# A change to a kernel

A Trainium2 kernel in raw Bass. Each change is traced through the code before it is run; then its result is given, and at the end why.

## The inputs

From the reference program:

~~~python
D_MODEL = 1024
BATCH = 1
SEQ = 256
DEPTH = 2
HEAD_DIM = 64
BLOCK = 128
LRU_WIDTH = D_MODEL // 2
LRU_BLOCKS = 8
LRU_BLOCK = LRU_WIDTH // LRU_BLOCKS
CONV_WIDTH = 4
LRU_C = 8.0
FOX_HEADS = (D_MODEL // 2) // HEAD_DIM
DIL_HEADS = (D_MODEL // 2) // HEAD_DIM
DIL_PATTERN = ((128, 1), (512, 4), (2048, 16))
SWA_Q_HEADS = (D_MODEL // 2) // HEAD_DIM
SWA_KV_HEADS = 2
SWA_WINDOW = 128
MEM_LEN = 256
XA_HEADS = 4
XA_HEAD_DIM = D_MODEL // XA_HEADS
D_FF = 4 * D_MODEL
ROPE_THETA = 10000.0
EPS = 1e-6
N_EVEN = (DEPTH + 1) // 2
N_ODD = DEPTH // 2
FOX_W = FOX_HEADS * HEAD_DIM
DIL_W = DIL_HEADS * HEAD_DIM
SWA_QW = SWA_Q_HEADS * HEAD_DIM
SWA_KW = SWA_KV_HEADS * HEAD_DIM
AB_IN = 2 * LRU_WIDTH + 3 * FOX_W + FOX_HEADS
AB_MIX = LRU_WIDTH + FOX_W
CD_IN = 3 * DIL_W + SWA_QW + 2 * SWA_KW
CD_MIX = DIL_W + SWA_QW
DEPTH_2 = 1
GRID_W = 64
N_Q_HEADS = 8
N_KV_HEADS = 2
ATTN_WIDTH = N_Q_HEADS * HEAD_DIM
KV_WIDTH = N_KV_HEADS * HEAD_DIM
Q_BLOCK = 128
DN_HEADS = 8
def setup_inputs(seed=0):
    out = dict(first_inputs(seed))
    for name, value in second_inputs(seed + 1).items():
        if name != "x":
            out[name + "_2"] = value
    return out
def setup_inputs(seed=0):
    import zlib
    import numpy as np
    out = dict(_drawn_inputs(seed))
    spreads = {}
    factors = {'lru_b_a': 8.0,
     'lru_b_i': 3.425,
     'cd_sink': 8.0,
     'xa_norm': 3.073,
     'b_ada_2': 5.005,
     'norm1_w_2': 3.358,
     'q_norm_w_2': 8.0,
     'k_norm_w_2': 8.0,
     'dn_norm_w_2': 7.719,
     'norm2_w_2': 3.332}
    for name, (base, spread) in spreads.items():
        noise = np.random.default_rng([zlib.crc32(name.encode()), seed]).standard_normal(out[name].shape)
        drawn = base * np.exp(spread * noise) if base else spread * noise
        out[name] = __import__('jax').numpy.asarray(drawn.astype(out[name].dtype))
    for name, factor in factors.items():
        out[name] = (out[name] * factor).astype(out[name].dtype)
    return out
~~~

## The kernel

This version passes the check below. Parts that the changes do not touch are left out, as marked.

~~~python
import math
from contextlib import ExitStack
import numpy as np
import concourse.bass as bass
from concourse import mybir
F32 = mybir.dt.float32
ALU = mybir.AluOpType
ACT = mybir.ActivationFunctionType
AX = mybir.AxisListType
P = 128
S = 256
D = 1024
DC = D // P
TT = S // P
# ... lines 15 to 23 left out
SLOTS = 6
# ... lines 25 to 103 left out
    for layer in range(2):
# ... lines 105 to 133 left out
def program(nc, a, out, plan):
    ctx = ExitStack()
    with ctx:
        def sb(name, n):
            return ctx.enter_context(nc.sbuf_tensor(name, [P, n], F32))
        def sem(name):
            return ctx.enter_context(nc.semaphore(name))
# ... lines 141 to 143 left out
        arena, lru_w_, rtp = sb("arena", 13104), sb("lru_w", 1024), sb("root_pairs", 1024)
        more, rt, rs, sml = sb("more", 1280), sb("root", S), sb("rstd", S), sb("sml", 760)
        pb = ctx.enter_context(nc.psum_tensor("pb", [P, 8, 512], F32))
        def view(t, at, *shape):
            v = t[:, at:at + math.prod(shape)]
            if len(shape) == 2:
                return v.rearrange("p (a b) -> p a b", a=shape[0])
            if len(shape) == 3:
                return v.rearrange("p (a b c) -> p a b c", a=shape[0], b=shape[1])
            return v
# ... lines 154 to 164 left out
        qT, kT, vt, yT = (view(arena, 2048 * i, *((2, 1024) if i == 2 else (DC, S))) for i in range(4))
        pr2, pr, pT = view(arena, 8192, 4, 2, S), view(arena, 9216, 2, 2, S), view(arena, 10240, 2, 512)
        sq, epsm = view(arena, 8192, DC, S), view(more, 1152, P)
        up, uc = view(side, 0, 4, 259), view(side, 1040, 4, S)
        gt = view(arena, 6144, 4, S)
        lru_w = view(lru_w_, 0, 8, P)
        l_r, l_i, l_a = view(side, 0, 4, S), view(arena, 8192, 4, S), view(arena, 9216, 4, S)
        l_g = view(lru_w_, 0, 4, S)
        fz = [arena[0:8, 1024 + S * i:1024 + S * (i + 1)] for i in range(4)]
        fy = [arena[0:8, 3072 + S * i:3072 + S * (i + 1)] for i in range(4)]
        cc = view(arena, 3072 + 3 * S, S)
        zr, ra, rb = view(arena, 6144, 14, S), view(arena, 9728, 2, S), view(arena, 10240, 2, S)
        hid, hrelu = view(arena, 0, FC, S), view(arena, 10240, 2, 512)
# ... lines 178 to 183 stand in the diff
        tA, tB = view(arena, 7168, 4, S), view(arena, 8192, 4, S)
        cth, dzt = view(arena, 5120, 4, S), view(more, 0, 4, S)
        gq, gk, gv = view(side, 0, 4, S), view(arena, 3072, 2, S), view(arena, 3584, 2, P)
        ra2, rb2 = view(arena, 4096, 2, S), view(arena, 4608, 2, S)
        gaT, d_o = view(side, 1024, 4, S), view(side, 0, 4, S)
        ktok, vtok = view(arena, 9216, 2, 512), view(arena, 10240, 2, 512)
        sqk, gsq, gksq = view(arena, 7168, DC, S), view(lru_w_, 0, 4, S), view(rtp, 0, 2, S)
        s_A, s_L, s_R, s_tmp = arena[:, 7168:8192], arena[:, 8192:9216], arena[:, 11312:12336], arena[:, 3840:4096]
        s_RT = s_A
        Tc, T64 = view(arena, 12336, 16, NB), view(arena, 5120, 16, 2 * NB)
        Xc, X6c = view(rtp, 0, 16, NB), view(lru_w_, 0, 16, 2 * NB)
        d_qg, d_kg = view(cons, LATE, 8, P), view(cons, LATE + 1024, 8, P)
        d_kd, d_S = view(arena, 4096, 2, 8, HD), view(arena, 11312, 2, 8, HD)
        d_vf, d_vs, d_v2 = view(more, 0, 2, 8, HD), view(arena, 7168, 2, 8, HD), view(arena, 8192, 2, 8, HD)
        osq = view(arena, 8192, 4, S)
        dnT = view(arena, 3072, 4, S)
        h2t, xe = (lru_w_, rtp), (view(hTt, 0, 4, 512), view(arena, 8192, 4, 512))
        rw = [more[0:NE, S * i:S * (i + 1)] for i in range(4)]
        Ph, Pq = view(arena, 10240, 2, 512), view(side, 1024, 2, 2 * P)
        tg, hg = view(side, 0, 2, S), view(side, 512, 2, S)
        hgT, yq, PGq = view(side, 1536, 2, 2, P), view(arena, 11264, 2, S), view(arena, 11776, 2, S)
# ... lines 205 to 218 left out
        top8, warm, eps2, gg, spare = small(8), small(1), small(1), small(8), small(4)
        units = [(a["w_dense"][u], *size) for u, size in enumerate(plan[0])]
        ada_units = plan[1]
        GATES_AT = plan[2]
# ... lines 223 to 225 left out
        slot_of = [u % SLOTS for u in range(GATES_AT)] + [R0, R1, R0, R1, R0, R1, LSLOT, R0]
        d_LT, d_AT, d_TT = (view(ring, i * UNIT, 2, 16, P) for i in (LSLOT, ASLOT, TSLOT))
        def last_in(slot, u):
            before = [v for v in range(u) if slot_of[v] == slot]
            return before[-1] if before else None
        def slot_at(i):
            return (ring, i * UNIT) if i < SLOTS else ((arena, 4096), (arena, 0))[i - SLOTS]
        def slot_ap(u):
            w, nr, ncol = units[u]
            t, at = slot_at(slot_of[u])
            if u >= NDENSE:
                return t[:, at:at + UNIT]
            return t[:, at:at + (nr // P) * ncol].rearrange("p (c n) -> p c n", n=ncol)
        ESLOT = [ASLOT, TSLOT, SLOTS, R1, SLOTS + 1, LSLOT, R0, GSLOT]
        for e in range(NE):
            for j in range(NU):
                units.append((a["w_experts"][NU * e + j], D, 512))
                slot_of.append(ESLOT[(NU * e + j) % len(ESLOT)])
        nth = [slot_of[:u + 1].count(slot_of[u]) for u in range(len(units))]
        sga, sgd = view(ring, GSLOT * UNIT, DC, S), view(ring, GSLOT * UNIT + DC * S, DC, S)
        loaded = [sem(f"slot_loaded{i}") for i in range(SLOTS + 2)]
        filled = [sem(f"bank_filled{i}") for i in range(8)]
        freed = [sem(f"bank_freed{i}") for i in range(8)]
# ... lines 249 to 254 stand in the diff
        mn_ready = sem("mem_normed")
        pads, uc_ready, gin_ready, gth_ready = sem("pads_zeroed"), sem("u_convolved"), sem("gelu_inner"), sem("gelu_tanh")
        hb_ready, ly_ready, la_ready = sem("half_biases"), sem("lru_exponent"), sem("lru_decay")
        lw_ready, lx_ready, lru_out = sem("lru_ratio"), sem("lru_root"), sem("lru_out")
        sp_abs, sp_exp, f_ready = sem("softplus_abs"), sem("softplus_exp"), sem("forget_cumulated")
        rot_ready = sem("rotated")
        mx_ready, p_ready, pn_ready, pt_ready = sem("row_max"), sem("probs_raw"), sem("probs_scaled"), sem("probs_turned")
        hid_ready = sem("mlp_squared")
        c_tanh, c_ready, ada_ready = sem("c_tanh"), sem("c_silu"), sem("modulation_rows_summed")
        cin_ready, cv_ready, cvt_ready, cvs_ready = sem("conv_in"), sem("convolved"), sem("conv_tanh"), sem("conv_silu")
        l2_sq, l2_ready = sem("head_squares"), sem("head_normed")
        ba_th, g_ready, gc_ready, gx_ready = sem("beta_tanh"), sem("log_decay"), sem("cumulated"), sem("decay_rate")
        dd_ready, dec_ready, er_ready = sem("decay_diff"), sem("decay_exp"), sem("decay_row_exp")
        kg_ready, kd_ready, ekd_ready, ekx_ready = sem("decayed_kq"), sem("decayed_k_rows"), sem("tile_decay"), sem("tile_exp")
        dn_ready, dzt_ready = sem("delta_gated"), sem("dz_tanh")
        mg_ready = sem("merged")
        rt_mx, rt_e, aff_ready = sem("router_max"), sem("router_exp"), sem("affinity")
        sel_ready, P_ready, PG_ready = sem("selection"), sem("one_hot"), sem("one_hot_gated")
        eth_ready, eg_ready, hg_ready = sem("expert_tanh"), sem("expert_gate"), sem("expert_hidden")
        fin_out = sem("result_chunks")
        dve_step, act_step = sem("dve_step"), sem("act_step")
        blocks_out, blocks_in, inv_out = sem("blocks_stored"), sem("blocks_loaded"), sem("inverses_stored")
        tc_in, tt_in, t64_in = sem("small_inverses_loaded"), sem("diagonals_loaded"), sem("wide_inverses_loaded")
        one_ready, tt_zero, t64_zero, solved = sem("identity"), sem("diagonals_zeroed"), sem("wide_zeroed"), sem("solved")
        inv_ready, s_zero = sem("head_roots_inverted"), sem("states_zeroed")
        blk_d, inv_d, invT_d = (nc.dram_tensor(name, (P, NB * NB), F32).ap() for name in ("blocks", "inverses", "inverses_turned"))
        block = ctx.enter_context(nc.Block())
        fillings = {}
        marks = [0] * 8
        taken = [0] * 8
        unit_read = {}
        STAGES = [("fox", 8), ("xa0", 4), ("dil", 8), ("swa", 8), ("xa1", 4), ("gqa", 8)]
        HEADS = dict(STAGES)
        FIRST_HEAD = {}
        for _s, _h in STAGES:
            FIRST_HEAD[_s] = sum(HEADS[s] for s in FIRST_HEAD)
        CAUSAL = {"fox": "m_fox", "dil": "m_dil", "swa": "m_swa"}
        FOX = [("fox", p) for p in range(4)]
        CD = [(stage, p) for stage in ("dil", "swa") for p in range(4)]
        WIDE = ("xa0", "xa1")
        FINISHED = (0, 1, 2, 3, 6, 7, 4, 5)
# ... lines 296 to 302 stand in the diff
        SUMMED = ("mem", "xa0", "mlp0", "cd", "xa1", "mlp1", "final")
        FOLDED = ("mlp0", "cd", "mlp1")
        def raw(k):
            return (lru_w_, rtp)[k // 4][:, S * (k % 4):S * (k % 4) + S]
        PAIRS = [gq[:, 0:2, :], gq[:, 2:4, :], gk]
        QROOT, QINV = rtp[0:16, 512:768], rtp[0:16, 768:1024]
        def at_n(h):
            return 8 * (h % 2) + 2 * (h // 2)
        def rows_of(g, n=NB):
            return slice(n * g, n * g + n)
        def copied(eng, *names):
            for name in names:
                b, _, use = fillings[name]
                eng.wait_ge(freed[b], use)
        def outs(stage):
            step = 1 if stage in WIDE else 2
            return [f"o{FIRST_HEAD[stage] + h}" for h in range(0, HEADS[stage], step)]
# ... lines 320 to 326 left out
        def _(pe):
            at, bank, hs = [0], [0], [0]
            def fill(name, b=None):
                if b is None:
                    b = bank[0]
                    bank[0] = (b + 1) % 4
                if taken[b]:
                    pe.wait_ge(freed[b], taken[b])
                taken[b] += 1
                fillings[name] = (b, None, taken[b])
                return pb[:, b, :]
            def mark(ins, name, complete=True, u=None):
                b, _, use = fillings[name]
                marks[b] += 1
                ins.then_inc(filled[b], 1)
                if complete:
                    fillings[name] = (b, marks[b], use)
                if u is not None:
                    unit_read[u] = (b, marks[b])
            def take():
# ... lines 347 to 350 left out
                pe.wait_ge(loaded[slot_of[u]], 16 * nth[u])
                return slot_ap(u), u
            def mm(o, l, r, st, sp):
                return nc.tensor.matmul(o, l, r, start=st, stop=sp)
            def chunk_wait(signal):
                base = hs[0]
                hs[0] += 8
                return lambda k: pe.wait_ge(signal, base + k + 1)
            def columns(tag, rhs, kc=DC, ready=None, middle=None, banks=(None, None), order=None):
                w, u = take()
                nt = w.shape[2] // P
                for b in range(0, nt, 2):
                    ps = fill(f"{tag}{b // 2}", banks[b // 2])
                    for j in range(2):
                        for i, k in enumerate(order or range(kc)):
# ... lines 366 to 372 left out
            def raw_columns(tag, norm_tag):
                base = 8 * FOLDED.index(norm_tag)
                columns(tag, raw, ready=lambda i: pe.wait_ge(raw_ready, base + i + 1), middle=norm_tag,
# ... lines 376 to 380 left out
            def rows(tag, lhs, w, u, c0, n):
                for t in range(TT):
                    ps = fill(f"{tag}{t}")
                    for k in range(DC):
                        last = mm(ps[:, 0:n], (lhs(k) if callable(lhs) else lhs[:, k, :])[:, t * P:(t + 1) * P], w[:, k, c0:c0 + n],
                                  k == 0, k == DC - 1)
                    mark(last, f"{tag}{t}", u=u if t == TT - 1 else None)
# ... lines 388 to 400 left out
            def gates(n, part, parts, b=None):
                if part == 0:
# ... lines 403 to 406 left out
                for m in range(2 * DC * part // parts, 2 * DC * (part + 1) // parts):
# ... lines 408 to 410 left out
                if part == parts - 1:
                    mark(last, f"sg{n // 2}_{n % 2}", u=u if n % 2 else None)
            proj = {}
            def open_projection(tag):
                proj["w"] = [take(), take()]
                proj["tag"] = tag
                proj["banks"] = [fill(f"{tag}{b // 2}_{b % 2}", b) for b in range(4)]
            def project(k, half_=None, first=False, final=False):
                for c in range(DC) if half_ is None else range(4 * half_, 4 * half_ + 4):
                    w, u = proj["w"][c // 4]
                    last = nc.tensor.matmul(proj["banks"][c // 2][:, (c % 2) * S:(c % 2 + 1) * S],
                                            w[:, k, (c % 4) * P:(c % 4 + 1) * P], yT[:, k, :],
                                            start=first and c % 2 == 0, stop=final, skip_group_check=True)
                    if final and c % 2:
                        mark(last, f"{proj['tag']}{c // 4}_{c % 4 // 2}", u=u if c % 4 == 3 else None)
            def between_fox(h, part):
                if h < 4:
                    if part == 0:
                        pe.wait_ge(lru_out, h + 1)
                    project(h, part, first=h == 0)
                elif h < 6:
                    copied(pe, f"o{2 * (h - 4)}")
                    project(h, part)
                elif h + part == 7:
                    copied(pe, "o4")
                    project(6, h - 6)
            def between_cd(g, part):
                if g >= 2 and (g + part) % 2 == 1:
                    c = (g - 2) // 2
                    copied(pe, f"o{FIRST_HEAD['dil'] + 2 * c}")
                    project(c, 1 - part, first=c == 0)
            def between_cross(stage, h, part):
                if h and (h > 1 or part):
                    k = 2 * (h - 1) - 1 + part
                    copied(pe, f"o{FIRST_HEAD[stage] + k // 2}")
                    project(k, first=k == 0)
            def paired(items, ready, between):
                def scores(item):
                    stage, p = item
                    if p == 0:
                        ready[stage]()
                    ps = [fill(f"s{first(item) + e}", 4 + e) for e in range(2)]
                    last = [None, None]
                    for qb in range(2):
                        nk = P if qb == 0 else S
                        for e in range(2):
                            q = qT[half(e), p if stage != "swa" else 4 + p, qb * P:(qb + 1) * P]
                            k = kT[half(e), p if stage != "swa" else 4 + p // 2, 0:nk]
                            last[e] = mm(ps[e][:, qb * S:qb * S + nk], q, k, True, stage != "fox")
                        if stage == "fox":
# ... lines 461 to 475 left out
                def weigh(item):
                    stage, p = item
                    n = first(item)
                    copied(pe, f"t{n}", f"t{n + 1}")
                    at_ = [512 + HD * (p // 2) if stage == "swa" else HD * (2 * p + e) for e in range(2)]
                    ps = fill(f"early{n}", 6)
                    for e in range(2):
                        last = mm(ps[half(e), 384:512], vt[:, 0, at_[e]:at_[e] + HD], pT[:, e, 0:P], True, True)
                    mark(last, f"early{n}")
                    ps = fill(f"o{n}", 7)
                    for kb in range(2):
                        for e in range(2):
                            last = mm(ps[half(e), 384:512], vt[:, kb, at_[e]:at_[e] + HD],
# ... lines 489 to 491 left out
                for i, item in enumerate(items):
# ... lines 493 to 500 left out
            def attention(stage, ready, between=None):
                h0, heads, wide = FIRST_HEAD[stage], HEADS[stage], stage in WIDE
# ... lines 503 to 507 left out
                def values(h, kb):
                    if wide:
                        return [vt[:, kb, 256 * h + P * j:256 * h + P * (j + 1)] for j in range(2)]
                    return [gv[:, kb, HD * (h // 4):HD * (h // 4) + HD]]
                def scores(h):
                    n = h0 + h
                    ps = fill(f"s{n}", 4 + n % 2)
                    for qb in range(2):
                        ops = operands(h)
                        for j, (q, k) in enumerate(ops):
# ... lines 518 to 529 left out
                def weigh(h):
# ... lines 531 to 535 left out
                    for j in range(2 if wide else 1):
                        o = ps[:, j * S:(j + 1) * S] if wide else ps[half(h), 0:S]
                        mm(o, values(h, 0)[j], pT[:, n % 2, 0:S], True, False)
                        last = mm(o, values(h, 1)[j], pT[:, n % 2, S:2 * S], False, True)
# ... lines 540 to 544 left out
                for h in range(heads):
                    if stage == "gqa" and h < 6:
# ... lines 547 to 552 left out
                    if stage == "gqa" and h < 6:
# ... lines 554 to 569 left out
            def turn_gates(e):
                pe.wait_ge(PG_ready, e + 1)
                ps = fill(f"pg{e}", 2)
                for t in range(TT):
# ... lines 574 to 593 left out
            def combine(e):
                copied(pe, f"dn{e}", f"pg{e}")
                for c in range(2):
                    for q in range(4):
                        last = nc.tensor.matmul(pb[:, 4 + q, c * S:(c + 1) * S], yq[quad(q), e % 2, c * P:(c + 1) * P],
                                                PGq[quad(q), e % 2, :], start=e == 0 and c == 0, stop=e == NE - 1,
                                                skip_group_check=True)
# ... lines 601 to 623 left out
            rows("ab_v", hT, w, u, 0, 512)
            def fox_ready():
                copied(pe, *(f"ab_{t}{i}" for t in "qkv" for i in range(2)))
                pe.wait_ge(f_ready, 1)
            open_projection("abo")
            paired(FOX, {"fox": fox_ready}, between_fox)
            norm_of_sum("mem", hT, 4)
            copied(pe, "o6")
            project(7, final=True)
            def cross(layer):
                columns(f"xk{layer}_0_", raw, ready=lambda k: pe.wait_ge(mn_ready, 9 * layer + k + 1), banks=(5, 6))
                norm_of_sum(f"xa{layer}")
# ... lines 636 to 650 stand in the diff
                project(7, final=True)
            def modulation(i):
                pe.wait_ge(ada_ready, i + 1)
                ps = fill(f"ada{i}", 4)
                for f in range(4):
                    last = mm(ps[:, f:f + 1], ada_acc[:, i % 4, f * P:(f + 1) * P], ones[:, 0:1], True, True)
                mark(last, f"ada{i}")
            def mlp(layer):
                raw_columns(f"up{layer}_0_", f"mlp{layer}")
                ready = chunk_wait(h_ready)
# ... lines 661 to 665 left out
                for i in range(8):
# ... lines 667 to 670 left out
                    down_unit[layer, i] = u
                    h = hid[:, 8 * g:8 * g + 8, :]
                    rows_ = {"11": lambda k: h[:, k, TOK[0]], "12": lambda k: h[:, 4 + k, TOK[0]], "22": lambda k: h[:, 4 + k, TOK[1]]}
                    rows_ |= {f"s{j + 1}": lambda k, j=j: hsum[j][:, k, :] for j in range(4)}
                    cols_ = {"11": lambda k: w[:, k, FEAT[0]], "21": lambda k: w[:, 4 + k, FEAT[0]], "22": lambda k: w[:, 4 + k, FEAT[1]],
                             "t1": lambda k: wsum[0][:, k, :], "t2": lambda k: wsum[1][:, k, :], "t3": lambda k: w[:, k, FEAT[1]],
                             "t4": wide_sum}
                    step = 8 * (8 * layer + i)
                    products = (((0, 0), "11", "11", 0), ((3, 1), "12", "21", 0), ((1, 1), "s1", "t1", 2),
                                ((2, 0), "s2", "t2", 4), ((1, 0), "22", "t4", 5), ((2, 1), "s3", "t3", 7), ((3, 0), "s4", "22", 8))
                    order = (0, 2, 3, 4, 5, 6, 1) if g == 3 else range(7)
                    for n in order:
# ... lines 683 to 685 left out
                        for k in range(4):
                            if side_ == 0 and n < 2 and k % 2 == 0:
                                pe.wait_ge(hid_ready, 16 * layer + 4 * g + 2 * n + k // 2 + 1)
                            last = nc.tensor.matmul(pq[j[0]][:, FEAT[j[1]]], rows_[l](k), cols_[r](k),
                                                    start=g == 0 and k == 0 and n < 4, stop=g == 3 and k == 3,
                                                    skip_group_check=True)
                        if n >= 2 or g == 3:
                            mark(last, f"pq{layer}_{side_}_{j[0]}", g == 3, u if n == order[-1] else None)
                            product_done[layer, i, n] = (pq_bank := fillings[f"pq{layer}_{side_}_{j[0]}"][0], marks[pq_bank])
                    if i == 0:
                        modulation(6 * layer + 5)
                    if i in (5, 7):
                        for f in (2, 3, 0, 1):
                            ps = fill(f"dn{layer}_{i // 4 - (i == 5)}_{f}", f)
                            for t in range(TT):
                                pe.wait_ge(q_ready, 8 * layer + 4 * (i == 7) + (4, 1, 3, 2)[2 * (f // 2) + t])
                                last = nc.tensor.transpose(ps[:, TOK[t]], quarters[2 * t + f // 2][:, (f % 2) * P:(f % 2 + 1) * P], ident)
# ... lines 703 to 716 left out
            rows("cd_vc", hT, w, u, 0, 512)
# ... lines 718 to 722 left out
            rows("cd_vd", hT, w, u, 2 * P, P)
# ... lines 724 to 736 left out
            sums = [fill("norm_final"), fill("norm_n1")]
            pe.wait_ge(sum_ready, SUMMED.index("final") + 1)
            mm(sums[0][:, 0:S], ones, sq[:, 0, :], True, False)
            mm(sums[1][:, 0:S], ones, raw(0), True, False)
            mm(sums[1][:, 0:S], epsm, sq[:, 0, :], False, False)
            pe.wait_ge(norm_sq, 8 * NORMS.index("final") + 16)
            mm(sums[1][:, 0:S], ones, raw(FINISHED[7]), False, False)
            mark(mm(sums[1][:, 0:S], epsm, sq[:, FINISHED[7], :], False, True), "norm_n1")
            mark(mm(sums[0][:, 0:S], ones, sq[:, FINISHED[7], :], False, True), "norm_final")
            ready = chunk_wait(h_ready)
            ps = fill("ba")
            for t in range(TT):
# ... lines 749 to 758 left out
            for t in range(TT):
# ... lines 760 to 763 left out
            def head_sums(tag, chunks, b=None):
                ps = fill(f"{tag}_sum", b)
                for i, (c, sq_, count) in enumerate(chunks):
# ... lines 767 to 784 left out
            rows("av", hT, w, u, 2 * P, P)
            def triangle(h):
                r, c = half(h), h // 2
                ps = fill(f"kk{h}", 4 + 2 * (h % 2))
                for t in range(TT):
# ... lines 790 to 794 left out
                for d in range(2):
                    for t in range(TT):
# ... lines 797 to 801 left out
            for i, tag in enumerate(("dv", "dz")):
# ... lines 803 to 824 left out
            attention("gqa", gqa_ready)
            pe.wait_ge(cvs_ready, 3)
            for i in range(2):
                for t in range(TT):
# ... lines 829 to 833 left out
            def one(b, rows_, at, n, l, r):
                return mm(pb[rows_, b, at:at + n], l, r, True, True)
# ... lines 836 to 890 left out
            copied(pe, *(f"tok{i}{t}" for i in range(2) for t in range(TT)))
# ... lines 892 to 919 left out
            for b in range(2):
                ps = [fill(f"do{e}{b}", (0, 6)[e] + b) for e in range(2)]
                for c in (2 * b, 2 * b + 1):
                    for t in range(TT):
# ... lines 924 to 958 left out
            for k in range(DC):
                ready(k)
                for t in range(TT):
                    last = nc.tensor.matmul(ps[:, 16 * t:16 * t + 16], hT[:, k, t * P:(t + 1) * P], w_rt[:, k, :],
                                            start=k == 0 and t == 0, stop=k == DC - 1, skip_group_check=True)
            mark(last, "router")
            for t in range(TT):
# ... lines 966 to 972 left out
            for t in range(TT):
# ... lines 974 to 977 left out
            for t in range(TT):
# ... lines 979 to 982 left out
            def gather(g, i, b=None):
                ps = fill(f"xe{g}{i}", b)
                for c in range(4):
                    for t in range(TT):
# ... lines 987 to 1003 left out
        def full(eng, name):
            b, m, _ = fillings[name]
            eng.wait_ge(filled[b], m)
            return pb[:, b, :], freed[b]
# ... lines 1008 to 1012 left out
        def _(sp):
# ... lines 1014 to 1038 left out
            for u in range(len(units)):
                w, nr, ncol = units[u]
                t, at = slot_at(slot_of[u])
                if u == 2:
                    sp.dma_start(lru_w_[:, :], a["lru_w"]).then_inc(lru_w_in, 16)
                    sp.dma_start(cons[:, EARLY:NCON], a["cons"][:, EARLY:NCON]).then_inc(late_in, 16)
                before = NDENSE - 1 if u == NDENSE + len(ESLOT) - 1 else last_in(slot_of[u], u)
# ... lines 1046 to 1055 left out
                elif before is not None:
                    b, m = unit_read[before]
                    sp.wait_ge(filled[b], m)
                n = nr // P * ncol
                sp.dma_start(t[:, at:at + n], w[:, 0:n]).then_inc(loaded[slot_of[u]], 16)
# ... lines 1061 to 1070 left out
        def _(pool):
# ... lines 1072 to 1074 left out
            pool.wait_ge(mn_ready, 9)
            for c in range(DC):
                nc.gpsimd.tensor_scalar(raw(c), memT[:, c, :], col("mem_norm1", c), None, ALU.mult).then_inc(mn_ready, 1)
# ... lines 1078 to 1082 left out
            pool.wait_ge(filled[b], m)
# ... lines 1084 to 1111 left out
        def _(act):
            def fn(o, i, f, **kw):
                return nc.scalar.activation(o, i, f, **kw)
            steps = [0]
            def link(ins):
                steps[0] += 1
                ins.then_inc(act_step, 1)
                act.wait_ge(act_step, steps[0])
            def copy(name, dst, src=lambda ps: ps, scale=1.0):
                ps, free = full(act, name)
                fn(dst, src(ps), ACT.Copy, scale=scale).then_inc(free, 1)
            def squares(src, names=None, signal=None, base=0, dst=sq):
                for c in range(DC):
                    if names is not None:
                        copied(act, names[c])
                    if signal is not None:
                        act.wait_ge(signal, base + c + 1)
# ... lines 1129 to 1151 left out
            def paired(items, out_of, more_=None):
                def exps(item):
                    stage, p = item
                    for e in range(2):
# ... lines 1156 to 1160 left out
                        if stage == "swa":
# ... lines 1162 to 1167 left out
                for i, item in enumerate(items):
# ... lines 1169 to 1175 left out
            def attention(stage, out_of):
                h0, heads, wide = FIRST_HEAD[stage], HEADS[stage], stage in WIDE
                def exps(h):
                    n = h0 + h
                    e = n % 2
                    act.wait_ge(mx_ready, n + 1)
                    ps, free = full(act, f"s{n}")
                    for qb in range(2):
                        ins = fn(pr[:, e, qb, :], pairs(ps)[:, qb, :], ACT.Exp, bias=nmx[:, e, qb:qb + 1],
                                 accum_out=den[:, e, qb:qb + 1])
                    ins.then_inc(free, 1)
                exps(0)
                for h in range(heads):
                    if h + 1 < heads:
                        exps(h + 1)
                    copy(f"t{h0 + h}", pT[:, (h0 + h) % 2, :])
                    if wide:
                        copy(f"o{h0 + h}", yT[:, 2 * h:2 * h + 2, :], pairs)
                    elif h % 2:
                        copy(f"o{h0 + h - 1}", out_of(h // 2), lambda ps: ps[:, 0:S])
                    if stage == "gqa" and h in (1, 3, 5):
                        gates(3 + h // 2)
# ... lines 1198 to 1231 left out
            for t in range(TT):
                copy(f"ab_v{t}", vt[:, t, 0:512])
# ... lines 1234 to 1237 left out
                    fn(hT[:, c:c + 4, :], memT[:, c:c + 4, :], ACT.Square).then_inc(norm_sq, 4)
            paired(FOX, lambda c: yT[:, 4 + c, :], mem_squares)
            def cross(layer, added):
                if layer == 0:
                    root("mem")
                pair_squares(added)
                for j in range(2):
                    copy(f"xk{layer}_0_{j}", kT[:, 2 * j:2 * j + 2, :], pairs)
                root(f"xa{layer}")
# ... lines 1247 to 1254 stand in the diff
            def mlp(layer):
                pair_squares(f"xo{layer}_")
                root(f"mlp{layer}")
                for n in range(16):
                    copied(act, f"up{layer}_{n // 2}_{n % 2}")
                    fn(hid[:, 2 * n:2 * n + 2, :], pairs(hrelu[:, n % 2, :]), ACT.Square).then_inc(hid_ready, 1)
                for i in range(2):
                    if i:
                        copied(act, *(f"dn{layer}_0_{f}" for f in range(4)))
                    b, m = product_done[layer, 4 * i + 3, 0]
                    act.wait_ge(filled[b], m)
                    ps = pb[:, b, :]
                    fn(quarters[0], ps[:, FEAT[0]], ACT.Copy).then_inc(q_copied, 1)
                    for c in FINISHED[4 * i:4 * i + 4]:
# ... lines 1269 to 1271 left out
                        else:
                            fn(sq[:, c, :], xT[:, c, :], ACT.Square)
                            fn(raw(c), xT[:, c, :], ACT.Square, scale=col("final_norm", c)).then_inc(norm_sq, 2)
# ... lines 1275 to 1279 left out
            for t in range(TT):
                copy(f"cd_vc{t}", vt[:, t, 0:512])
# ... lines 1282 to 1285 left out
            for t in range(TT):
                copy(f"cd_vd{t}", vt[:, t, 512:640], lambda ps: ps[:, 0:P])
# ... lines 1288 to 1293 left out
            fn(raw(1), ps[:, 0:S], ACT.Sqrt, scale=1.0 / D, bias=eps).then_inc(free, 1)
# ... lines 1295 to 1333 left out
            for t in range(TT):
# ... lines 1335 to 1355 left out
            attention("gqa", lambda c: gaT[:, c, :])
            for t in range(TT):
                copy(f"tok0{t}", ktok[:, t, :])
            for t in range(TT):
# ... lines 1360 to 1391 left out
            for t in range(TT):
# ... lines 1393 to 1395 left out
            for t in range(TT):
# ... lines 1397 to 1409 left out
        def _(dve):
            V = nc.vector
            steps = [0]
            def link(ins):
                steps[0] += 1
                ins.then_inc(dve_step, 1)
                dve.wait_ge(dve_step, steps[0])
# ... lines 1417 to 1431 left out
            def add(tag, gain=None):
                for i in range(4):
# ... lines 1434 to 1436 left out
                    if gain is not None:
                        copied(dve, name)
                        for c in (2 * i, 2 * i + 1):
                            V.tensor_scalar(raw(c), xT[:, c, :], gain(c), None, ALU.mult).then_inc(raw_ready, 1)
            def sum_pairs(tag):
                base = 8 * NORMS.index(tag)
                for i in range(1, 4):
                    dve.wait_ge(norm_sq, base + 2 * i + 2)
# ... lines 1445 to 1458 left out
            def paired(items, more_=None):
                for item in items:
                    stage, p = item
                    for e in range(2):
                        n = first(item) + e
                        ps, free = full(dve, f"s{n}")
                        for qb in range(2):
                            nk = P if qb == 0 else S
                            start = col("sink", 2 * p + e) if stage == "swa" else NEG
                            ins = V.tensor_tensor_reduce(
                                out=pr2[:, n % 4, qb, 0:nk], in0=ps[:, qb * S:qb * S + nk],
                                in1=con(CAUSAL[stage], 2, S)[:, qb, 0:nk],
# ... lines 1471 to 1474 left out
                    for e in range(2):
# ... lines 1476 to 1478 left out
                        if stage == "swa":
# ... lines 1480 to 1487 left out
            def attention(stage, between=None):
                h0, heads = FIRST_HEAD[stage], HEADS[stage]
                def row_max(h):
                    n = h0 + h
                    ps, free = full(dve, f"s{n}")
                    V.tensor_reduce(nmx[:, n % 2, :], pairs(ps), AX.X, ALU.max, negate=True).then_inc(mx_ready, 1)
                def scale(h):
                    n = h0 + h
                    e = n % 2
                    copied(dve, f"s{n}")
                    link(V.reciprocal(den[:, e, :], den[:, e, :]))
                    for qb in range(2):
                        ins = V.tensor_scalar(pr[:, e, qb, :], pr[:, e, qb, :], den[:, e, qb:qb + 1], None, ALU.mult)
                    ins.then_inc(pn_ready, 1)
                row_max(0)
                for h in range(heads):
                    if h + 1 < heads:
                        row_max(h + 1)
                    scale(h)
                    if between is not None:
                        between(h)
# ... lines 1509 to 1566 left out
                link(V.tensor_tensor(hT[:, 0:4, :], hT[:, 0:4, :], hT[:, 4:8, :], ALU.add))
                link(V.tensor_tensor(hT[:, 0:2, :], hT[:, 0:2, :], hT[:, 2:4, :], ALU.add))
                V.tensor_tensor(hT[:, 0, :], hT[:, 0, :], hT[:, 1, :], ALU.add).then_inc(sum_ready, 1)
            paired(FOX, sum_memory)
            invert("mem")
            for c in range(DC):
                V.scalar_tensor_tensor(raw(c), memT[:, c, :], col("mem_norm0", c), rs[:, :], ALU.mult, ALU.mult).then_inc(mn_ready, 1)
            add("abo")
            dve.wait_ge(mn_ready, 8)
            V.tensor_tensor(memT, memT, by_rstd(DC), ALU.mult).then_inc(mn_ready, 1)
# ... lines 1577 to 1584 stand in the diff
                if k == 0:
                    if i == 0:
                        dve.wait_ge(c_ready, 1)
                    dve.wait_ge(loaded[slot_of[u]], 16 * nth[u])
                    link(V.tensor_scalar(acc, w, csil[:, 0:1], None, ALU.mult))
                    return
                ins = V.scalar_tensor_tensor(acc, w, csil[:, k:k + 1], acc, ALU.mult, ALU.add)
                if k < DC - 1:
                    link(ins)
# ... lines 1594 to 1598 left out
            def mlp(layer, gain=None):
# ... lines 1600 to 1629 left out
                for at, c in enumerate(FINISHED):
# ... lines 1631 to 1636 left out
                    if gain is not None:
                        copied(dve, name)
                        V.tensor_scalar(raw(c), xT[:, c, :], gain(c), None, ALU.mult).then_inc(raw_ready, 1)
# ... lines 1640 to 1643 left out
            def prepare(layer, i):
                u, g = down_unit[layer, i], i % 4
                w, h = slot_ap(u), hid[:, 8 * g:8 * g + 8, :]
                step = 8 * (8 * layer + i)
                def used(n):
                    if i:
                        b, m = product_done[layer, i - 1, n]
                        dve.wait_ge(filled[b], m)
# ... lines 1652 to 1657 left out
                dve.wait_ge(loaded[slot_of[u]], 16 * nth[u])
                w11, w12, w21, w22 = (w[:, HALF[a_], FEAT[b_]] for a_ in range(2) for b_ in range(2))
                h11, h12, h21, h22 = (h[:, HALF[b_], TOK[a_]] for a_ in range(2) for b_ in range(2))
                used(2)
                combine(wsum[0], w12, w11, ALU.subtract)
                combine(hsum[0], h21, h22, ALU.add)
                used(3)
                dve.wait_ge(ws_ready, step + 2)
                combine(wsum[1], w22, wsum[0], ALU.subtract)
                combine(hsum[1], hsum[0], h11, ALU.subtract)
                used(4)
                dve.wait_ge(ws_ready, step + 4)
                combine(wsum[2], wsum[1][:, 0:3, :], w21[:, 0:3, :], ALU.subtract, False)
                combine(wide_sum(3), wsum[1][:, 3, :], w21[:, 3, :], ALU.subtract)
                used(5)
                combine(hsum[2], h11, h21, ALU.subtract)
                combine(w12, w22, w12, ALU.subtract)
                used(6)
                combine(hsum[3], h12, hsum[1], ALU.subtract)
            def collect(layer, i):
                banks = [fillings[f"pq{layer}_{i}_{j}"][0] for j in range(4)]
                ps = [pb[:, b, :] for b in banks]
                def product(n):
                    b, m = product_done[layer, 4 * i + 3, n]
                    dve.wait_ge(filled[b], m)
                c11, c12, c21, c22 = quarters
                dve.wait_ge(q_copied, 2 * layer + i + 1)
                product(5)
                link(V.tensor_tensor(c12, c11, ps[2][:, FEAT[0]], ALU.add))
                link(V.tensor_tensor(c22, c12, ps[2][:, FEAT[1]], ALU.add))
                link(V.tensor_tensor(c12, c12, ps[1][:, FEAT[1]], ALU.add))
                V.tensor_tensor(c21, c22, ps[1][:, FEAT[0]], ALU.subtract).then_inc(q_ready, 1)
                V.tensor_tensor(c22, c22, ps[1][:, FEAT[1]], ALU.add).then_inc(q_ready, 1)
                product(1)
                V.tensor_tensor(c12, c12, ps[3][:, FEAT[0]], ALU.add).then_inc(q_ready, 1)
                V.tensor_tensor(c11, c11, ps[3][:, FEAT[1]], ALU.add).then_inc(q_ready, 1)
                for j, b in enumerate(banks):
                    V.memset(spare[:, j:j + 1], 0.0).then_inc(freed[b], 1)
            def add_both(at):
                c = FINISHED[at]
                dve.wait_ge(norm_sq, 8 * NORMS.index("final") + 2 * at + 2)
                for first_, other in ((sq[:, 0, :], sq[:, c, :]), (raw(0), raw(c))):
# ... lines 1700 to 1744 left out
            link(V.reciprocal(rs[:, :], raw(1)))
# ... lines 1746 to 1765 left out
            for t in range(TT):
# ... lines 1767 to 1778 left out
            for t in range(TT):
# ... lines 1780 to 1789 left out
            V.tensor_tensor(ekd, sp_a[0], gct, ALU.subtract).then_inc(ekd_ready, 1)
# ... lines 1791 to 1795 left out
            def differences(h):
                ps, _ = full(dve, f"gr{h}")
                for j in range(4):
                    d, t = j // 2, j % 2
                    ins = V.scalar_tensor_tensor(d_LT[:, d, at_n(h) + t, :], ps[:, j * P:(j + 1) * P],
                                                 gct[:, t, 8 * d + h:8 * d + h + 1], neg[:, d, :], ALU.subtract, ALU.add)
# ... lines 1802 to 1838 left out
            def substitute(j):
# ... lines 1840 to 1843 left out
                link(V.tensor_tensor(result[:, j + 1:NB, 0:w], result[:, j + 1:NB, 0:w], tmp, ALU.subtract))
# ... lines 1845 to 1854 left out
            attention("gqa", solve)
# ... lines 1856 to 1948 left out
            def gated(e):
                V.tensor_tensor(Pq[:, e % 2, :].rearrange("p (t q r) -> p t q r", t=TT, q=4),
                                Ph[:, :, e * CAP:(e + 1) * CAP].unsqueeze(2).broadcast_to([P, TT, 4, CAP]),
                                aff[:, :, e:e + 1].unsqueeze(3).broadcast_to([P, TT, 4, CAP]), ALU.mult).then_inc(PG_ready, 1)
# ... lines 1953 to 1974 left out
def kernel(**inputs):
# ... lines 1976 to 2019 left out
    weights = {name: a[name][0] for name in ("ab_w_in", "ab_w_out", "cd_w_in", "cd_w_out", "w_ada_2", "w_in_2",
# ... lines 2021 to 2026 left out
    for u, (w, r0, nr, c0, ncol) in enumerate(units):
        part = w[r0:r0 + nr, c0:c0 + ncol].reshape(nr // P, P, ncol).transpose(1, 0, 2)
# ... lines 2029 to 2037 left out
~~~

## The check

Each version is built for the chip and then run in the instruction-level simulator with its race detector on. The run must end, and the outputs must be finite and agree with the reference within bounds. A version can fail by a data race, a semaphore race, a deadlock, NaN or inf, wrong values, a read of memory that it has not written, or a refusal by the build. The simulator fills memory that was never written with NaN and refuses most reads of bytes that still belong to an earlier tile.

## Change 1, to the kernel above

~~~diff
--- before.py
+++ after.py
@@ -178,6 +178,8 @@
         ada_acc = view(arena, 8192, 4, 512)
         wsum = [view(arena, 10240, 4, S), view(arena, 11264, 4, S), view(arena, 12288, 3, S)]
         hsum = [view(hTt, 512 * i, 4, P) for i in range(4)]
+        vw = [view(arena, 6144, 4, S), view(arena, 7168, 4, S), view(arena, 10240, 4, S)]
+        vh = [view(arena, 11264 + 512 * i, 4, P) for i in range(3)] + [view(more, 0, 4, P)]
         quarters = [more[:, S * i:S * (i + 1)] for i in range(4)]
         cv, cp = view(arena, 0, 12, S), view(arena, 8192, 12, 260)
         dz = view(arena, 6144, 4, S)
@@ -249,6 +251,7 @@
         small_in, late_in, lru_w_in = sem("small_loaded"), sem("constants_loaded"), sem("lru_w_loaded")
         x_in, mem_in, out_sent = sem("x_loaded"), sem("mem_loaded"), sem("out_sent")
         hs_ready = sem("h_scaled")
+        vw_ready, vh_ready, vp_ready, v_ready = sem("value_weights_summed"), sem("memory_summed"), sem("value_copied"), sem("values")
         ws_ready, q_copied, q_ready = sem("weights_and_rows_summed"), sem("first_product_copied"), sem("quarters")
         norm_sq, h_ready = sem("norm_squares"), sem("h_ready")
         sum_ready, raw_ready = sem("squares_summed"), sem("raw_rows")
@@ -296,7 +299,7 @@
         HALF = (slice(0, 4), slice(4, 8))
         TOK = (slice(0, P), slice(P, S))
         FEAT = (slice(0, S), slice(S, 2 * S))
-        product_done, down_unit = {}, {}
+        product_done, down_unit, value_unit = {}, {}, {}
         def wide_sum(k):
             return wsum[2][:, k, :] if k < 3 else rs[:, :]
         NORMS = ("ab", "mem", "xa0", "mlp0", "cd", "xa1", "mlp1", "final", "n1", "n2")
@@ -636,15 +639,37 @@
                 columns(f"xk{layer}_1_", raw)
                 for i in range(2):
                     w, u = take()
-                    rows(f"xv{layer}_{i}_", raw, w, u, 0, 512)
+                    value_unit[layer, i] = u
+                    n_ = 2 * layer + i
+                    pv = [fill(f"pv{layer}_{i}_{j}", j if i else 4 + j) for j in range(4)]
+                    m = [view(t, 0, 4, S) for t in (lru_w_, rtp)]
+                    rows_ = {"11": lambda k: m[0][:, k, TOK[0]], "12": lambda k: m[1][:, k, TOK[0]], "22": lambda k: m[1][:, k, TOK[1]]}
+                    rows_ |= {f"s{j + 1}": lambda k, j=j: vh[j][:, k, :] for j in range(4)}
+                    cols_ = {"11": lambda k: w[:, k, FEAT[0]], "21": lambda k: w[:, 4 + k, FEAT[0]], "22": lambda k: w[:, 4 + k, FEAT[1]],
+                             "t3": lambda k: w[:, k, FEAT[1]]}
+                    cols_ |= {t: lambda k, j=j: vw[j][:, k, :] for j, t in enumerate(("t1", "t2", "t4"))}
+                    for n, (j, l, r, sums, weights) in enumerate((((0, 0), "11", "11", 0, 0), ((3, 1), "12", "21", 0, 0),
+                                                                  ((1, 1), "s1", "t1", 1, 1), ((2, 0), "s2", "t2", 2, 2),
+                                                                  ((1, 0), "22", "t4", 0, 3), ((2, 1), "s3", "t3", 3, 4),
+                                                                  ((3, 0), "s4", "22", 4, 0))):
+                        if sums:
+                            pe.wait_ge(vh_ready, 4 * layer + sums)
+                        if weights:
+                            pe.wait_ge(vw_ready, 4 * n_ + weights)
+                        for k in range(4):
+                            last = nc.tensor.matmul(pv[j[0]][:, FEAT[j[1]]], rows_[l](k), cols_[r](k),
+                                                    start=k == 0 and n < 4, stop=k == 3, skip_group_check=True)
+                        mark(last, f"pv{layer}_{i}_{j[0]}", True, u if n == 6 else None)
+                        product_done["value", layer, i, n] = (pv_bank := fillings[f"pv{layer}_{i}_{j[0]}"][0], marks[pv_bank])
                 ready = chunk_wait(h_ready)
                 columns(f"xq{layer}_0_", hT, ready=ready)
                 columns(f"xq{layer}_1_", hT)
                 open_projection(f"xo{layer}_")
                 stage = f"xa{layer}"
-                attention(stage, lambda: copied(
-                    pe, *(f"x{t}{layer}_{i}_{j}" for t in "qkv" for i in range(2) for j in range(2))),
-                    lambda h, part: between_cross(stage, h, part))
+                def all_copied():
+                    pe.wait_ge(v_ready, 8 * (layer + 1))
+                    copied(pe, *(f"x{t}{layer}_{i}_{j}" for t in "qk" for i in range(2) for j in range(2)))
+                attention(stage, all_copied, lambda h, part: between_cross(stage, h, part))
                 project(5)
                 copied(pe, *outs(stage))
                 project(6)
@@ -1247,8 +1272,9 @@
                 for j in range(2):
                     copy(f"xk{layer}_1_{j}", kT[:, 4 + 2 * j:6 + 2 * j, :], pairs)
                 for i in range(2):
-                    for t in range(TT):
-                        copy(f"xv{layer}_{i}_{t}", vt[:, t, 512 * i:512 * (i + 1)])
+                    b, m = product_done["value", layer, i, 0]
+                    act.wait_ge(filled[b], m)
+                    fn(vt[:, 0, 512 * i:512 * i + S], pb[:, b, 0:S], ACT.Copy).then_inc(vp_ready, 1)
                 for i in range(4):
                     copy(f"xq{layer}_{i // 2}_{i % 2}", qT[:, 2 * i:2 * i + 2, :], pairs, 1.0 / 16)
                 attention(f"xa{layer}", None)
@@ -1577,8 +1603,64 @@
             def cross(layer):
                 sum_pairs(f"xa{layer}")
                 norm(f"xa{layer}", lambda c: col(f"xa_norm{layer}", c))
+                prepare_values(layer, 0)
+                prepare_values(layer, 1)
+                collect_values(layer, 0)
+                collect_values(layer, 1)
                 attention(f"xa{layer}")
                 add(f"xo{layer}_", lambda c: col(f"mlp_norm{layer}", c))
+            def prepare_values(layer, i):
+                u, base = value_unit[layer, i], 4 * (2 * layer + i)
+                w = slot_ap(u)
+                w11, w12, w21, w22 = (w[:, HALF[a_], FEAT[b_]] for a_ in range(2) for b_ in range(2))
+                m = [view(t, 0, 4, S) for t in (lru_w_, rtp)]
+                h11, h12, h21, h22 = (m[b_][:, :, TOK[a_]] for a_ in range(2) for b_ in range(2))
+                def used(n):
+                    if i:
+                        b, done = product_done["value", layer, 0, n]
+                        dve.wait_ge(filled[b], done)
+                def summed(j):
+                    dve.wait_ge(vw_ready, base + j)
+                dve.wait_ge(loaded[slot_of[u]], 16 * nth[u])
+                if i == 0:
+                    dve.wait_ge(mn_ready, 9 * layer + 8)
+                used(2)
+                V.tensor_tensor(vw[0], w12, w11, ALU.subtract).then_inc(vw_ready, 1)
+                if i == 0:
+                    V.tensor_tensor(vh[0], h21, h22, ALU.add).then_inc(vh_ready, 1)
+                summed(1)
+                used(3)
+                V.tensor_tensor(vw[1], w22, vw[0], ALU.subtract).then_inc(vw_ready, 1)
+                if i == 0:
+                    dve.wait_ge(vh_ready, 4 * layer + 1)
+                    V.tensor_tensor(vh[1], vh[0], h11, ALU.subtract).then_inc(vh_ready, 1)
+                summed(2)
+                used(4)
+                V.tensor_tensor(vw[2], vw[1], w21, ALU.subtract).then_inc(vw_ready, 1)
+                if i == 0:
+                    V.tensor_tensor(vh[2], h11, h21, ALU.subtract).then_inc(vh_ready, 1)
+                V.tensor_tensor(w12, w22, w12, ALU.subtract).then_inc(vw_ready, 1)
+                if i == 0:
+                    dve.wait_ge(vh_ready, 4 * layer + 2)
+                    V.tensor_tensor(vh[3], h12, vh[1], ALU.subtract).then_inc(vh_ready, 1)
+            def collect_values(layer, i):
+                banks = [fillings[f"pv{layer}_{i}_{j}"][0] for j in range(4)]
+                p = [pb[:, b, :] for b in banks]
+                c11, c12, c21, c22 = (vt[:, t, 512 * i + S * f:512 * i + S * (f + 1)] for t in range(TT) for f in range(2))
+                dve.wait_ge(vp_ready, 2 * layer + i + 1)
+                for n in (4, 5, 6):
+                    b, done = product_done["value", layer, i, n]
+                    dve.wait_ge(filled[b], done)
+                link(V.tensor_tensor(c12, c11, p[2][:, FEAT[0]], ALU.add))
+                V.tensor_tensor(c11, c11, p[3][:, FEAT[1]], ALU.add).then_inc(v_ready, 1)
+                link(V.tensor_tensor(c22, c12, p[2][:, FEAT[1]], ALU.add))
+                link(V.tensor_tensor(c12, c12, p[1][:, FEAT[1]], ALU.add))
+                V.tensor_tensor(c21, c22, p[1][:, FEAT[0]], ALU.subtract).then_inc(v_ready, 1)
+                V.tensor_tensor(c12, c12, p[3][:, FEAT[0]], ALU.add).then_inc(v_ready, 1)
+                dve.wait_ge(v_ready, 4 * (2 * layer + i) + 3)
+                V.tensor_tensor(c22, c22, p[1][:, FEAT[1]], ALU.add).then_inc(v_ready, 1)
+                for j, b in enumerate(banks):
+                    V.memset(spare[:, j:j + 1], 0.0).then_inc(freed[b], 1)
             def weigh_modulation(i, k):
                 u = [v for v in ada_units if ada_units[v] == i][0]
                 w, acc = slot_ap(u)[:, k, :], ada_acc[:, i % 4, :]
~~~

### Trace

1. The hunks in order.
 - Views: `vw` at arena 6144–8192 and 10240–11264. `vh` at arena 11264–12800 and more 0–512.
 - Four semaphores: `vw_ready`, `vh_ready`, `vp_ready`, `v_ready`.
 - A dict, `value_unit`.
 - PE: two `rows` calls per layer become seven products per half `i`, in banks 4–7 (i=0) and 0–3 (i=1). The attention gate now waits on `v_ready`.
 - ACT: four copies become two copies of product 0.
 - DVE: `prepare_values` and `collect_values`, placed before attention.

2. Algebra. The sums are S1=h21+h22, S2=S1−h11, S3=h11−h21, S4=h12−S2. The weight sums are T1=w12−w11, T2=w22−T1, T4=T2−w21, and T3=w22−w12 written in place over w12.
 - The banks hold (0,0)=h11w11, (3,1)=h12w21, (1,1)=S1T1, (2,0)=S2T2, (1,0)=h22T4, (2,1)=S3T3, (3,0)=S4w22.
 - Collection gives c12=P1+S2T2, c11=P1+h12w21, c22=c12+S3T3, c12+=S1T1, c21=c22−h22T4, c12+=S4w22, c22+=S1T1.
 - This is the Winograd form with every sign right. `m[b_][:, :, TOK[a_]]` matches the PE's "12" = `m[1]`, TOK[0].

3. PSUM flags. `start=k == 0 and n < 4`: n=0,1,2,3 open banks j=0,3,1,2, one each. n=4,5,6 write the other half of banks 1,2,3 without start. The Trainium skill's PSUM page says first_mm clears the bits of the whole 2 KiB bank and that a later matmul overwrites where the bit is clear. So k=0 of n=4 overwrites and k=1..3 add. Bank 0 holds only product 0, and nobody reads its other half.

4. Is ACT's read of bank 4 concurrent with a PE write there? ACT waits for the mark of n=0, and n=1..6 go to banks 7,5,6,5,6,7. DVE reads p[1], p[2] and p[3] only after the marks of n=4, 5 and 6, the last writes to those banks. DVE never reads p[0]. No two engines meet in a bank.

5. Bank accounting. Each `fill` raises `taken` once, and `collect_values` raises `freed[b]` once per bank by a memset. ACT's new copy adds no `freed`, and DVE has waited on `vp_ready >= 2*layer+i+1` first, so the release also covers ACT's read. The old rows used four rotating fills per layer, which leaves `bank[0]` unchanged modulo 4; the explicit fills leave it unchanged too, so the later rotation is the same.

6. Could the waits form a cycle?
 - PE fills 4–7, which need the earlier users' releases. xk0 (banks 5, 6) is copied by ACT before `root`.
 - PE fills 0–3 for i=1, which need the norm and xk1 banks. ACT's xk1 copies stand ahead of its value waits.
 - DVE runs norm, prepare 0, prepare 1, collect 0, collect 1. Prepare 1 needs products 2, 3 and 4 of i=0, which need only prepare 0.
 - PE's xq fills need collect 1, which needs ACT's second value copy. That copy comes before ACT's xq copies.
 - No edge points back. The weight loads of the cross stages need only earlier unit reads, which PE marks.

7. Counts.
 - `vw_ready`: four per half, base 4·(2·layer+i). For layer 1, i=1 the base is 12 and PE waits 13, 14, 15, 16 at n=2,3,4,5. The fourth increment is the w12 rewrite that n=5 reads.
 - `vh_ready`: four per layer; PE waits 1,2,3,4 at n=2,3,5,6 plus 4·layer.
 - `v_ready`: c11, c21, c12, c22 make four per half. The gate is 8 for layer 0 and 16 for layer 1.
 - The inner wait `4*(2*layer+i)+3` precedes the final c22 write and is met by c11, c21 and c12.

8. Same-engine hazards on DVE, where the Trainium skill's VectorE page warns that a read after a write needs a semaphore.
 - vw[1] reads vw[0] behind `summed(1)`; vw[2] reads vw[1] behind `summed(2)`.
 - vh[1] reads vh[0] behind `vh_ready` 4·layer+1; vh[3] reads vh[1] behind +2.
 - In the collection, c12, c22 and the second c12 are each linked. The `c11` overwrite follows the linked read of c11. The last c12 add follows the linked c12.
 Each read has its wait.

9. Reuse of vw by i=1. `used(2)`, `used(3)` and `used(4)` wait for products 2, 3 and 4 of i=0, the readers of vw[0], vw[1] and vw[2]. The vh tiles are written once per layer. The w12 rewrite hits a different unit for i=1, and PE reads that block only at n=5, after the fourth increment.

10. Does the slot reload run over DVE's in-place write? `unit_read` is set at n=6, which follows PE's wait for the fourth increment, so DVE's reads and its write of the unit are ordered before SP's wait on that mark.

11. Does vw collide with yT (arena 6144–8192) or pT (10240–11264)? Before cross 0, DVE runs `add("abo")`, whose banks are marked only at `project(7, final=True)`, after the last yT and pT reads. For cross 1 the preceding cd projection plays that part; its add is among lines left out. Afterwards ACT writes yT and pT only from banks that PE fills after all value products. sq and pr (8192–10240) do not touch vw.

12. vh at 11264–12800 ends below 13104. In mlp the same bytes are `wsum`, and more 0–1024 is `quarters`, so nothing kept past mlp0 lives there. An occupant live only around cross 0 would sit in lines left out.

13. Is m complete and stable? DVE waits `mn_ready` 8 for layer 0 (its own eight writes) and 17 for layer 1 (Pool's eight after 9). The next raw writes printed come in `add("xo…")`, after DVE's own reads and after PE's, since the xo banks follow. Pool's gate ahead of its raw writes is not printed; PE was already reading raw at this place in the old rows.

14. vt: ACT writes c11 at `vt[:, 0, 512*i:512*i+S]`, DVE the rest. PE reads vt in attention after `v_ready` 8, and ACT's part is covered through DVE's `vp_ready` wait. All 1024 columns of both token tiles are written.

15. Legality. Each DVE instruction takes at most one PSUM input, everything is fp32, and all operands start at partition 0. Shapes are [128,4,256] and [128,4,128] on both sides. `prepare_values` is defined after `cross`, and the names are looked up when `cross` is called; the call is not printed. `value_unit` and `product_done` are filled by the PE function, built first.

16. Weighing. No printed line fails. The riskiest new access is vw over yT and pT, closed by the filled-bank waits of the preceding projection's add; the in-place w12 is closed by the fourth `vw_ready`. What remains open is hidden users of arena 11264–12800 or more 0–512 around cross 0. The forecast is a pass.

Verdict before the run: it passes the check (chance of passing: 79 in 100).

### Result

The version passed the check.

## Why change 1 passed

A near version deadlocked:

~~~text
DeadlockException: Deadlock detected!
simulate(): machine quiescent with 21 timeline(s) still parked — deadlock:
  core 0 I-6013: parked on SemWait { wait: SyncWait { sync_type: semaphore, id: 108, ant_name: Some("bank_filled0"), wait_mode: sem_ge_imm, wait_value: Some(8), wait_reg: None }, receive_overhead_ns: 0 }
  core 0 I-632: parked on SemWait { wait: SyncWait { sync_type: semaphore, id: 119, ant_name: Some("bank_freed3"), wait_mode: sem_ge_imm, wait_value: Some(6), wait_reg: None }, receive_overhead_ns: 12 }
[cut]
~~~

From that version to this one:

~~~diff
--- before.py
+++ after.py
@@ -1609,4 +1609,5 @@
                 collect_values(layer, 1)
                 attention(f"xa{layer}")
+                add(f"xo{layer}_", lambda c: col(f"mlp_norm{layer}", c))
             def prepare_values(layer, i):
                 u, base = value_unit[layer, i], 4 * (2 * layer + i)
@@ -1661,5 +1662,4 @@
                 for j, b in enumerate(banks):
                     V.memset(spare[:, j:j + 1], 0.0).then_inc(freed[b], 1)
-                add(f"xo{layer}_", lambda c: col(f"mlp_norm{layer}", c))
             def weigh_modulation(i, k):
                 u = [v for v in ada_units if ada_units[v] == i][0]
~~~

It could most easily have broken in the DVE instruction order, which the near version got wrong. `collect_values(layer, 1)` releases banks 0–3, which `pv{layer}_1_{j}` holds, and gives the last four of the `v_ready` counts that `pe.wait_ge(v_ready, 8 * (layer + 1))` needs. The xo banks are 0–3 too (`fill(f"{tag}{b // 2}_{b % 2}", b)`), and are final only after attention.

Here `add(f"xo{layer}_", ...)` stands after `attention(f"xa{layer}")`. In the near version it closed `collect_values`, so the call with i=0 waited for xo results before `collect_values(layer, 1)` had run: DVE waited on PE, and PE on the release DVE had not reached.

The message fits. The wait on `bank_filled0` (I-6013) may be DVE in `add`, or SP in `sp.wait_ge(filled[b], m)` held behind a unit that PE has not read, and the wait on `bank_freed3` (I-632) likely PE filling bank 3 again, still held by `pv0_1_3`. It names no engine, and the wait inside `add` is in lines left out. The rule comes from the code: DVE must not wait for a PE result that needs a later DVE release.

On a chip. No chip run of this version is shown, and a pass in the simulator leaves that open.

The trace in hindsight. Step 6 decided it: it orders prepare 0, prepare 1, collect 0, collect 1 and finds no edge back, but never places `add(f"xo{layer}_", ...)` behind attention, the very line the near version misplaced. Step 13 is false in "Pool's gate ahead of its raw writes is not printed": `pool.wait_ge(mn_ready, 9)` is printed. Any wait on layer 0's readers would be in the lines left out before it. Steps 11 (cross 1), 12 and 13 rested partly on left-out lines. The pass shows that no conflict over arena 11264–12800 or `more` 0–512 was reported in the simulator.

To carry over. When helpers are added to one engine's stream in a change that reuses PSUM banks, check that no wait on a later PE result comes before the release or signal PE needs to reach that result.
